# A change to a kernel

A Trainium2 kernel in Tile. Each change is traced through the code before it is run; then its result is given, and at the end why.

## The inputs

From the reference program:

~~~python
D_MODEL = 1024
BATCH = 1
SEQ = 512
DEPTH = 2
CHUNK = 64
N_MIXERS = 2
N_SB_LAYERS = (DEPTH + 1) // 2
N_RG_LAYERS = DEPTH // 2
SB_HEADS = 16
SB_HEAD_DIM = D_MODEL // SB_HEADS
Q_BLOCK = 128
RG_WIDTH = D_MODEL
RG_BLOCKS = 16
RG_BLOCK_DIM = RG_WIDTH // RG_BLOCKS
RG_CONV = 4
RG_C = 8.0
D_FF = 4 * D_MODEL
EPS = 1e-6
kernel_name = 'hybrid_stickbreak_rglru_encoder'
_drawn_inputs = setup_inputs
def setup_inputs(seed: int = 0) -> dict:
    key = jax.random.key(seed)
    ks = jax.random.split(key, 20)
    f32 = jnp.float32
    res_scale = (2.0 * DEPTH) ** -0.5
    x = jax.random.normal(ks[0], (BATCH, SEQ, D_MODEL), f32)
    norm_mix = 1.0 + 0.02 * jax.random.normal(ks[1], (DEPTH, D_MODEL), f32)
    norm_mlp = 1.0 + 0.02 * jax.random.normal(ks[2], (DEPTH, D_MODEL), f32)
    mlp_w1 = jax.random.normal(ks[3], (DEPTH, D_MODEL, D_FF), f32) * D_MODEL ** -0.5
    mlp_w2 = jax.random.normal(ks[4], (DEPTH, D_FF, D_MODEL), f32) * (D_FF ** -0.5 * res_scale)
    sb_w_qkv = jax.random.normal(ks[5], (N_SB_LAYERS, D_MODEL, 3 * D_MODEL), f32) * D_MODEL ** -0.5
    sb_w_o = jax.random.normal(ks[6], (N_SB_LAYERS, D_MODEL, D_MODEL), f32) * (D_MODEL ** -0.5 * res_scale)
    rg_w_in = jax.random.normal(ks[7], (N_RG_LAYERS, D_MODEL, 2 * RG_WIDTH), f32) * D_MODEL ** -0.5
    rg_conv_w = jax.random.normal(ks[8], (N_RG_LAYERS, RG_CONV, RG_WIDTH), f32) * RG_CONV ** -0.5
    rg_conv_b = 0.01 * jax.random.normal(ks[9], (N_RG_LAYERS, RG_WIDTH), f32)
    rg_w_a = jax.random.normal(ks[10], (N_RG_LAYERS, RG_BLOCKS, RG_BLOCK_DIM, RG_BLOCK_DIM), f32) * RG_BLOCK_DIM ** -0.5
    rg_b_a = 0.01 * jax.random.normal(ks[11], (N_RG_LAYERS, RG_WIDTH), f32)
    rg_w_x = jax.random.normal(ks[12], (N_RG_LAYERS, RG_BLOCKS, RG_BLOCK_DIM, RG_BLOCK_DIM), f32) * RG_BLOCK_DIM ** -0.5
    rg_b_x = 0.01 * jax.random.normal(ks[13], (N_RG_LAYERS, RG_WIDTH), f32)
    u = jax.random.uniform(ks[14], (N_RG_LAYERS, RG_WIDTH), f32, 0.9, 0.999)
    s = u ** (1.0 / RG_C)
    rg_lambda = jnp.log(s) - jnp.log1p(-s)
    rg_w_o = jax.random.normal(ks[15], (N_RG_LAYERS, RG_WIDTH, D_MODEL), f32) * (RG_WIDTH ** -0.5 * res_scale)
    norm_final = 1.0 + 0.02 * jax.random.normal(ks[16], (D_MODEL,), f32)
    return {'x': x, 'norm_mix': norm_mix, 'norm_mlp': norm_mlp, 'mlp_w1': mlp_w1, 'mlp_w2': mlp_w2,
            'sb_w_qkv': sb_w_qkv, 'sb_w_o': sb_w_o, 'rg_w_in': rg_w_in, 'rg_conv_w': rg_conv_w,
            'rg_conv_b': rg_conv_b, 'rg_w_a': rg_w_a, 'rg_b_a': rg_b_a, 'rg_w_x': rg_w_x,
            'rg_b_x': rg_b_x, 'rg_lambda': rg_lambda, 'rg_w_o': rg_w_o, 'norm_final': norm_final}
def setup_inputs(seed=0):
    import zlib
    import numpy as np
    out = dict(_drawn_inputs(seed))
    spreads = {}
    factors = {'norm_mix': 4.687,
     'norm_mlp': 3.514,
     'rg_conv_b': 13.136,
     'rg_b_a': 64.0,
     'rg_b_x': 51.19,
     'norm_final': 8.1}
    for name, (base, spread) in spreads.items():
        noise = np.random.default_rng([zlib.crc32(name.encode()), seed]).standard_normal(out[name].shape)
        drawn = base * np.exp(spread * noise) if base else spread * noise
        out[name] = __import__('jax').numpy.asarray(drawn.astype(out[name].dtype))
    for name, factor in factors.items():
        out[name] = (out[name] * factor).astype(out[name].dtype)
    return out
~~~

## The kernel

This version passes the check below. Parts that the changes do not touch are left out, as marked.

~~~python
from contextlib import ExitStack, nullcontext
from itertools import chain, count, islice
import numpy as np
import concourse.bass as bass
import concourse.tile as tile
from concourse import mybir
from concourse.masks import make_identity
from concourse._compat import with_exitstack
F32 = mybir.dt.float32
F32R = mybir.dt.float32r
AF = mybir.ActivationFunctionType
ALU = mybir.AluOpType
PSUM = bass.MemoryType.PSUM
P = 128
S = 512
D = 1024
C = D // P
# ... lines 18 to 30 left out
CUT = 2
# ... lines 32 to 36 left out
SUMS = 5
# ... lines 38 to 56 left out
):
    nc = tc.nc
    V, A, G, PE = nc.vector, nc.scalar, nc.gpsimd, nc.tensor
    const = ctx.enter_context(tc.tile_pool(name="const", bufs=1))
    wpool = ctx.enter_context(tc.tile_pool(name="wpool", bufs=4))
    work = ctx.enter_context(tc.tile_pool(name="work", bufs=2))
    psum = ctx.enter_context(tc.tile_pool(name="psum", bufs=2, space=PSUM))
    TAGS = ("acc", "acc", "t", "t", "o", "o")
    turn = [0]
    def bank(tag=None):
        if tag is None:
            tag = TAGS[turn[0] % len(TAGS)]
            turn[0] += 1
        return psum.tile([P, S], F32, tag=tag, name=f"ps_{tag}")
    def f(ap):
        return ap.bitcast(F32)
# ... lines 73 to 82 left out
    A.activation(work.tile([P, 1], F32, tag="rt", name="early"), eps_t, AF.Sqrt)
# ... lines 84 to 95 left out
        A.activation(r, ps, AF.Sqrt, bias=eps_t, scale=1.0 / D)
        V.reciprocal(r, r)
        return r
    class Squares:
        def __init__(self):
            self.acc = work.tile([P, S], F32, tag="ssq", name="ssq", bufs=1)
            self.begun = False
        def chunk(self, c, xc, last=None, pool=None, e=V):
# ... lines 104 to 127 left out
    def slab_parts(src, cuts):
        raw = wpool.tile([P, C, P], F32, tag="raw", name="raw", bufs=3)
        wh = wpool.tile([P, C, P], F32R, tag="wh", name="wh")
        wl = wpool.tile([P, C, P], F32R, tag="wl", name="wl")
# ... lines 132 to 134 left out
        def part(i):
            k = slice(*cuts[i : i + 2])
            A.copy(wh[:, k, :], raw[:, k, :])
            V.tensor_tensor(wl[:, k, :], raw[:, k, :], f(wh[:, k, :]), ALU.subtract)
# ... lines 139 to 142 left out
    def slab(src, cut=1, ks=range(C)):
        raws = rawpools[next(loads) % len(rawpools)]
        raw = raws.tile([P, C, P], F32, tag="raw", name="raw", bufs=3 if raws is wpool else 1)
# ... lines 146 to 148 left out
        wh = pool.tile([P, C, P], F32R, tag="wh", name="wh")
        wl = pool.tile([P, C, P], F32R, tag="wl", name="wl")
# ... lines 151 to 160 left out
    def three(ps, ah, al, wh, wl, start, stop):
        PE.matmul(ps, wh, ah, start=start, stop=False)
        PE.matmul(ps, wl, ah, start=False, stop=False)
        PE.matmul(ps, wh, al, start=False, stop=stop)
    def dense(src, ah, al, tag=None, halves=None, ks=range(C), ps=None):
        wh, wl = halves or slab(src, ks=ks)
        ps = bank(tag) if ps is None else ps
# ... lines 168 to 170 left out
    def beside(ws, ah, al, pss, at, ks=range(C)):
# ... lines 172 to 182 left out
    def softplus():
        ab, pp, den, s1, s2, pl, _, _ = lams.values()
# ... lines 185 to 207 left out
    NB = S // P
# ... lines 209 to 215 left out
    with ExitStack() as actx:
        hp = actx.enter_context(tc.tile_pool(name="hp", bufs=2))
        sp = actx.enter_context(tc.tile_pool(name="sp", bufs=1))
        later = sp.tile([P, S], F32, tag="later", name="later")
# ... lines 220 to 276 left out
        def qk_steps(i, pair, then, halves=None, tag="acc"):
# ... lines 278 to 288 left out
        for _ in range(WARM):
# ... lines 290 to 293 left out
        first = [bank("acc") for _ in range(2)]
        sums = work.tile([P, S], F32, tag="ssq", name="ssq", bufs=1)
# ... lines 296 to 353 left out
        def v_steps(m, tags=("acc",) * NB):
            if m:
                ws = [slab(w_v[m, i], CUT) for i in range(2)]
            else:
                ws = [u[:2] for u in parts[4:]]
# ... lines 359 to 362 left out
            ws = [[t.rearrange("p (k two) f -> p k (two f)", two=2) for t in u] for u in ws]
# ... lines 364 to 409 left out
        class Spread:
            def __init__(self, tiles, k0):
                self.tiles = [t.rearrange("p (k f) -> p k f", f=P) for t in tiles]
                self.k0 = k0
# ... lines 414 to 416 left out
        def late_slab(c, k0, tags):
            raw = wpool.tile([P, C, P], F32, tag="raw", name="raw", bufs=3)
# ... lines 419 to 428 left out
        turns = [0]
        def score_steps(pair):
            for j in range(2):
                for qb in range(NB):
# ... lines 433 to 438 left out
                    keep = home_tile("keep", 4, "keep")
# ... lines 440 to 463 left out
        def low():
            pair, o = lows.pop()
            V.tensor_tensor(bl[:, pair, :], o, f(bh[:, pair, :]), ALU.subtract)
        def value_steps(pair):
            po, ready, left = {}, {}, {}
            o = None
            def turn(j, kb):
# ... lines 471 to 489 left out
            def times(j, kb):
                nonlocal o
                if o is None:
                    o = home_tile("osum", 1, "osum")
                if kb == 0:
                    po[j] = bank("o")
                mh, ml, q0 = ready[j, kb]
                vt = v[pair // 2, kb][:, pair % 2 * 2 + j, :]
                PE.matmul(po[j][:, q0:], vt, mh, start=kb == 0, stop=False)
                PE.matmul(po[j][:, q0:], vt, ml, start=False, stop=kb == NB - 1)
                if kb == NB - 1:
                    tmp = hp.tile([HD, S], F32, tag="otmp", name="otmp", bufs=1)
                    A.copy(tmp, po[j][HD:, :])
                    V.tensor_tensor(o[half[j], :], po[j][:HD, :], tmp, ALU.add)
            order = [(j, kb) for j in range(2) for kb in range(NB)]
# ... lines 505 to 553 left out
        steps = chain(*(g for g, _ in fill))
        n_fill = sum(n for _, n in fill)
        due = sorted(
            (start + i * span / n, x, i)
            for x, (gen, n, start, span) in enumerate(chains) for i in range(n)
        )
        done = 0
        for i in range(n_fill):
# ... lines 562 to 566 left out
            if i == LATE:
# ... lines 568 to 570 left out
                for c in early:
                    G.tensor_tensor(x[c], x[c], early[c], ALU.add)
            next(steps)
            if i in (SUMS, BROAD):
                next(inv)
            if i == LATE // 2:
                soft.send(marks["keep"])
            while done < len(due) and due[done][0] < i + 1:
                next(chains[due[done][1]][0])
                done += 1
        for _, x, _ in due[done:]:
            next(chains[x][0])
        for gen in (steps, *(c[0] for c in chains)):
            assert next(gen, None) is None
        for c in range(C - 1):
            for _ in so_more(c, C - 1):
# ... lines 587 to 589 left out
        x.append(home_tile(*HOMES[7], "x"))
        nc.sync.dma_start(out=x[7], in_=xT[:, 7, :])
    def add_x(c, ps):
        V.tensor_tensor(x[c], x[c], ps, ALU.add)
    def residual(srcs, gname, begun={}, ready={}):
        for c in range(C):
            add_x(c, begun[c][0] if c in begun else dense(srcs[c], bh, bl, halves=ready.get(c)))
            halves(gname, c, x[c])
    residual(w_so, "mlp0", so, so_next)
# ... lines 599 to 604 stand in the diff
            "P5": (5, "b11", "b12", "V", 3, False),
            "P6": (3, "b11", "b22", "X", 1, True),
            "P3": (4, "b22", None, "V", 1, False),
            "P7": (6, "b12", "b22", "X", 3, True),
            "P2": (1, "b21", None, "W", 0, False),
            "P4": (2, "b11", "b21", "X", 2, False),
        }
        SOURCES = {"b11": (0, 0), "b12": (0, 1), "b21": (1, 0), "b22": (1, 1)}
# ... lines 613 to 618 stand in the diff
            ]
            self.begun, self.a = set(), {}
            self.turns = count()
            self.blocks = ExitStack()
            self.bp = self.blocks.enter_context(tc.tile_pool(name=f"blocks{layer}", bufs=2))
            self.u, self.lows, self.s3, self.slots = {}, {}, [], None
            self.s41 = self.bp.tile([P, C // 2, S], F32R, tag="s41", name="s41", bufs=1)
        def y(self, t, h):
            return self.c[t // 2 * 2 + h][:, t % 2, :]
        def bank(self):
            tag = self.BANKS[next(self.turns) % 8]
            return bank("acc" if tag == "a" else tag)
        def u_tile(self, p):
            if p not in self.u:
# ... lines 633 to 639 stand in the diff
                ws = [slab(w_m1[self.layer, i]) for i in range(2)]
                beside(ws, xgh, xgl, self.first, {})
            if self.first:
                ps = self.first.pop(0)
            else:
                ps = dense(w_m1[self.layer, c], xgh, xgl, ps=self.bank())
            p, i, a = c // 4, c % 4 // 2, c % 2
            t = self.u_tile(p)[:, i, 1:3, :] if a else self.u_tile(p)[:, i, 0:4:3, :]
            A.activation(t, ps.rearrange("p (h n) -> p h n", h=2), AF.Relu)
            self.square(t)
        def places(self, p):
            if p not in self.a:
                if p == 0:
                    self.a[p] = [
                        t.rearrange("p c s -> p (c s)")[:, : 14 * HS].rearrange(
# ... lines 655 to 658 left out
                else:
                    self.a[p] = [
                        self.bp.tile([P, 2, BLOCKS, HS], F32R, tag=t, name=t, bufs=1)
                        for t in ("sh", "sl")
                    ]
            return self.a[p]
# ... lines 665 to 679 stand in the diff
                c, ts = ((k, lo), (C // 2 + k, lo), (C // 2 + k, hi))[block]
                return xgh[:, c, ts], xgl[:, c, ts]
            if block == 3:
                return self.s2(k), self.lows[k][:, lo]
            if block == 6:
                return xgh[:, k, hi], self.lows[k][:, hi]
            ts = lo if block == 4 else hi
            return self.s41[:, k, ts], self.lows[C // 2 + k][:, ts]
        def s2(self, k):
            return (bh, bl)[k // 2][:, C - 1, k % 2 * HS : (k % 2 + 1) * HS]
        def sums_of_x(self, k):
            lo, hi = slice(0, HS), slice(HS, S)
# ... lines 692 to 700 stand in the diff
            V.tensor_tensor(v[:, lo], u[:, lo], v[:, lo], ALU.add)
        def low(self, c):
            n = len(self.lows)
            if n == 0:
                t = self.mp.tile([P, S], F32R, tag="low", name="low", bufs=1)
            else:
                tag, bufs = HOMES[0] if n % 2 else HOMES[C // 2]
                t = home.tile([P, S], F32R, tag=tag, name="low", bufs=bufs)
            self.lows[c] = t
            return t
        def halves_of_sums(self, k):
            lo, hi = slice(0, HS), slice(HS, S)
            u, v = x[k], x[C // 2 + k]
            if k % 2 == 0:
                self.s3.append(work.tile([P, S], F32R, tag="r", name="s3"))
            s3 = self.s3[-1][:, hi if k % 2 else lo]
            low = self.low(k)
            A.copy(self.s2(k), u[:, lo])
            V.tensor_tensor(low[:, lo], u[:, lo], f(self.s2(k)), ALU.subtract)
            A.copy(s3, u[:, hi])
            V.tensor_tensor(low[:, hi], u[:, hi], f(s3), ALU.subtract)
            low = self.low(C // 2 + k)
            A.copy(self.s41[:, k, :], v)
            V.tensor_tensor(low, v, f(self.s41[:, k, :]), ALU.subtract)
        def replace(self):
            for i, t in enumerate(self.s3):
                A.copy(xgh[:, 2 * i : 2 * i + 2, HS:], f(t).rearrange("p (k n) -> p k n", k=2))
        def slots_of(self, p):
            if p == 0:
                u = self.u_tile(p)
                return [u[:, :, j, :] for j in range(4)]
            tags = ("sq", "sq", "r", "r")
            return [
                work.tile([P, S], F32, tag=t, name="u").rearrange("p (i n) -> p i n", i=2) for t in tags
# ... lines 735 to 796 stand in the diff
        }
        FROM_UP = {
            (0, "b11"): (0, "b11"), (0, "b12"): (0, "b12"), (1, "b11"): (0, "b22"),
            (1, "b12"): (1, "b22"), (0, "b22"): (1, "b12"), (1, "b22"): (1, "b11"),
        }
        def units(self, sources, come_from):
            if self.slots is None:
                self.slots = {at: i for i, at in enumerate(come_from)}
            else:
                self.slots = {at: self.slots[old] for at, old in come_from.items()}
            return [{"src": src} for src in sources]
        def load(self, units, *ats):
            for g, tag in ats:
                t = self.bp.tile([P, 2, S], F32, tag=f"b{self.slots[g, tag]}", name=tag, bufs=1)
                nc.sync.dma_start(out=t.rearrange("p j n -> p (j n)"), in_=units[g]["src"](tag))
                units[g][tag] = t
        def from_up(self, q4):
            return self.units(
                [
                    lambda tag, p=p: w_up[self.layer, q4 - 1, p, *self.SOURCES[tag]].rearrange(
                        "p k n -> p (k n)"
                    )
                    for p in range(2)
                ],
                self.FROM_DOWN,
            )
        def from_down(self, q4):
            return self.units(
                [
                    lambda tag, g=g: w_dn[self.layer, q4, g, *self.SOURCES[tag]].rearrange(
                        "p j n -> p (j n)"
                    )
                    for g in range(2)
                ],
                self.FROM_UP,
            )
        def operand(self, raw, high=None, low=None):
            pool = wpools[next(slabs) % len(wpools)]
            wh = pool.tile([P, C, P], F32R, tag="wh", name="wh")
# ... lines 836 to 861 stand in the diff
            wh, wl = w
            for jj in range(2):
                h, l = (t[:, jj, block, ts] for t in self.a[g])
                first, last = new and g == jj == 0, g == jj == 1
                for n, (m, y) in enumerate(((h, wh), (h, wl), (l, wh))):
                    PE.matmul(
                        ps, m, y[:, jj, cols], start=first and n == 0,
                        stop=last and n == 2, skip_group_check=not new,
                    )
        def collect(self, name, i, ps, cols=slice(0, S)):
            out, less = self.PRODUCTS[name][4:]
            y = self.c[out][:, i, cols]
# ... lines 874 to 928 stand in the diff
                if c % 2:
# ... lines 930 to 935 stand in the diff
                if c in range(1, 5):
                    for n in range(2 * c - 2, 2 * c):
                        with tc.issue_after(self.squares.ins):
                            self.sq.chunk(n, x[n], e=V)
# ... lines 940 to 972 stand in the diff
        dram = mctx.enter_context(tc.tile_pool(name="dram", bufs=1, space=bass.MemoryType.DRAM))
        away = dram.tile([P, C, S], F32, tag="away", name="away")
        squares = Squares()
        last = {}
        def feature(c, tag):
            pt = bank(tag)
            for t in range(NB):
                PE.transpose(
                    pt[:, t * P : (t + 1) * P], mlp.y(t, c // 4)[:, c % 4 * P : (c % 4 + 1) * P],
# ... lines 982 to 984 left out
            last["low"] = halves("mix1", c, x[c])
        def end(ws, xs):
            for i in range(2):
                for g in range(2):
                    mlp.times("P4", g, i, ws[g], xs[i], False)
                mlp.collect("P4", i, xs[i])
                if i == 0:
                    for c in range(4, C):
                        feature(c, "zzoo"[c - 4])
                        squares.chunk(c, x[c], e=G)
        def between(c):
            nc.sync.dma_start(out=away[:, c, :], in_=x[c])
            if c == C - 1:
                soft.send(mlp.ready)
        def back():
            for c in range(C):
# ... lines 1001 to 1007 stand in the diff
            {
                1: lambda: [feature(c, "z") for c in range(2)],
                2: lambda: [feature(c, "o") for c in range(2, 4)],
            },
            (*range(4, C), *range(4)),
        )
        behind[0] = last["low"].ins
        third = slab(w_in[C + 2])
        behind[0] = None
        sq = squares
        with tc.tile_pool(name="squares", bufs=4) as pool:
            for c in range(4):
                sq.chunk(c, x[c], last["low"], pool)
# ... lines 1021 to 1024 left out
    with ExitStack() as rctx:
# ... lines 1026 to 1028 left out
        for i in range(2):
            t = rp1.tile([P, 2, P], F32, tag=f"graw{i}", name=f"graw{i}")
            G.memset(t, 0.0)
            graws.append(t)
        def gate_weights(c):
            raw = graws[c % 2]
            for j in range(2):
                a = slice(j * HD, (j + 1) * HD)
                nc.sync.dma_start(out=raw[a, :, a], in_=w_gate[a, c])
            wh = rp2.tile([P, 2, P], F32R, tag="gh", name="gh", bufs=3)
            wl = rp2.tile([P, 2, P], F32R, tag="gl", name="gl", bufs=3)
            A.copy(wh, raw)
            V.tensor_tensor(wl, raw, f(wh), ALU.subtract)
# ... lines 1042 to 1045 left out
        def after(act):
            return tc.issue_after(act.ins) if act is not None else nullcontext()
        xc, aa, om, z, hs, gin, gw = ({} for _ in range(7))
        TURNS = ["acc", "acc", "t", "t", "o", *("acc", "acc", "t", "t") * 3]
        turns = [0, 0]
        first = [*begin]
# ... lines 1052 to 1054 left out
        def dense_in(i):
            adding[0] = turns[0] >= 6
            if r is None:
                first.append(bank("t"))
                beside([third], xgh, xgl, first[2:], {4: norm})
# ... lines 1060 to 1064 left out
        def conv(c):
# ... lines 1066 to 1082 left out
            high = A.copy(xch, x0)
            low = V.tensor_tensor(xcl, x0, f(xch), ALU.subtract)
# ... lines 1085 to 1158 left out
    with ExitStack() as mctx:
        lp = mctx.enter_context(tc.tile_pool(name="last", bufs=1))
        mlp = Mlp(mctx, 1)
        def between(c):
# ... lines 1163 to 1165 left out
            for h in range(2):
                pt = mlp.bank()
                for i in range(4):
                    PE.transpose(
                        pt[:, i * P : (i + 1) * P], x[4 * h + i][:, t * P : (t + 1) * P], ident
                    )
                A.copy(mlp.y(t, h), pt)
                mlp.begun.add((t // 2 * 2 + h, t % 2))
        gb = []
        def factors():
            for h in range(2):
                gb.append(home_tile(*HOMES[h], "gb"))
# ... lines 1178 to 1180 left out
        A.activation(lp.tile([P, 1], F32, tag="rt", name="early"), eps_t, AF.Sqrt)
        ss = lp.tile([P, NB, 3], F32, tag="ss", name="ss")
        bias = lp.tile([P, NB], F32, tag="bias", name="bias")
        def square(t, h, i, cols=slice(0, S), end=False):
            junk = work.tile([P, S], F32, tag="sq", name="junk")
            A.activation(
                junk[:, cols], mlp.y(t, h)[:, cols], AF.Square, accum_out=ss[:, t, i : i + 1]
            )
            if not end:
                A.activation(
                    bias[:, t : t + 1], ss[:, t, i : i + 1], AF.Identity,
                    bias=bias[:, t : t + 1] if i else eps_t, scale=1.0 / D,
                )
        def scaled(t, h, cols=slice(0, S)):
            y = mlp.y(t, h)[:, cols]
            G.tensor_tensor(y, y, gb[h][:, cols], ALU.mult)
        def finish(t, h, i, cut=None, last=None):
            ts = slice(t * P, (t + 1) * P)
            rt = work.tile([P, 1], F32, tag="rt", name="rt")
            A.activation(rt, ss[:, t, i : i + 1], AF.Sqrt, bias=bias[:, t : t + 1], scale=1.0 / D)
            V.reciprocal(rt, rt)
            done, y = mlp.y(t, 1 - h), mlp.y(t, h)
            A.activation(done, done, AF.Copy, scale=rt)
            nc.sync.dma_start(out=out[ts, (1 - h) * S : (2 - h) * S], in_=done)
            with tc.issue_after(last.ins) if last else nullcontext():
                V.scalar_tensor_tensor(
                    y[:, cut:], y[:, cut:], rt, gb[h][:, cut:],
                    ALU.mult, ALU.mult,
                )
            if cut:
                V.tensor_scalar(y[:, :cut], y[:, :cut], rt, None, ALU.mult)
            nc.sync.dma_start(out=out[ts, h * S : (h + 1) * S], in_=y)
        def end(ws, xs):
            for t in range(2):
# ... lines 1215 to 1221 stand in the diff
            for g in range(2):
                mlp.times("P4", g, 0, ws[g], xs[0], False)
            mlp.collect("P4", 0, xs[0])
            square(2, 0, 1, end=True)
            finish(2, 0, 1)
            mlp.collect("P4", 1, xs[1])
            for i in range(2):
                cols = slice(i * HS, (i + 1) * HS)
                ps = mlp.bank()[:, :HS]
                for g in range(2):
                    mlp.times("P4", g, 1, ws[g], ps, True, cols)
                mlp.collect("P4", 1, ps, cols)
                square(3, 0, 1 + i, cols, end=i == 1)
                if i == 0:
# ... lines 1236 to 1242 stand in the diff
    ("mix0", C), ("mix1", C), ("mlp0", C), ("mlp1", C), ("conv", 4 * C),
    ("conv_b", C), ("b_a", C), ("b_x", C), ("lam", C),
):
    COLS[_name] = (_n, _w)
    _n += _w
# ... lines 1248 to 1253 left out
def kernel(**inputs):
# ... lines 1255 to 1287 left out
    args = [
        nc.dram_tensor(f"in_{k}", a.shape, mybir.dt.from_np(a.dtype), kind="ExternalInput").ap()
        for k, a in arrays.items()
    ]
    args.append(nc.dram_tensor("out_0", (S, D), F32, kind="ExternalOutput").ap())
# ... lines 1293 to 1296 left out
~~~

## The check

Each version is built for the chip and then run in the instruction-level simulator with its race detector on. The run must end, and the outputs must be finite and agree with the reference within bounds. A version can fail by a data race, a semaphore race, a deadlock, NaN or inf, wrong values, a read of memory that it has not written, or a refusal by the build. The simulator fills memory that was never written with NaN and refuses most reads of bytes that still belong to an earlier tile. Tile gives a tile its slot at its first write; tiles of one tag take their slots in the order in which the code first writes them, while other ready work may be reordered; a deadlock over slots is found when the kernel is built.

## Change 1, to the kernel above

~~~diff
--- before.py
+++ after.py
@@ -599,6 +599,19 @@
     NQ = DFF // D
     HS = S // 2
     BLOCKS = 7
+    class Ordered:
+        def __init__(self, e):
+            self.e, self.on, self.prev = e, False, None
+        def __getattr__(self, name):
+            def do(*args, **kwargs):
+                with tc.issue_after(self.prev.ins) if self.prev else nullcontext():
+                    ins = getattr(self.e, name)(*args, **kwargs)
+                if self.on:
+                    self.prev = ins
+                return ins
+            return do
+        def turn(self, on):
+            self.on, self.prev = on, None
     class Mlp:
         PRODUCTS = {
             "P1": (0, "b11", None, "X", 0, False),
@@ -613,6 +626,7 @@
         BANKS = "oottaazz"
         def __init__(self, ctx, layer):
             self.layer, self.sq, self.first = layer, Squares(), None
+            self.V, self.A = Ordered(V), Ordered(A)
             self.mp = ctx.enter_context(tc.tile_pool(name=f"mlp{layer}", bufs=2))
             self.c = [
                 self.mp.tile([P, 2, S], F32, tag=f"c{i}", name=f"c{i}", bufs=1) for i in range(4)
@@ -633,7 +647,7 @@
                 self.u[p] = self.mp.tile([P, 2, 4, HS], F32, tag="u", name="u", bufs=1)
             return self.u[p]
         def square(self, t):
-            self.squares = A.activation(t, t, AF.Square)
+            self.squares = self.A.activation(t, t, AF.Square)
         def squared(self, c):
             if self.first is None:
                 self.first = [self.bank() for _ in range(2)]
@@ -665,15 +679,15 @@
         def split(self, p, i, of, to):
             h, l = (t[:, i, to, :] for t in self.places(p))
             u = self.u[p][:, i, of, :]
-            self.high = A.copy(h, u)
-            self.ready = V.tensor_tensor(l, u, f(h), ALU.subtract)
+            self.high = self.A.copy(h, u)
+            self.ready = self.V.tensor_tensor(l, u, f(h), ALU.subtract)
         SUMS = (
             (2, 3, 2, ALU.subtract), (3, 0, 3, ALU.subtract), (0, 2, 0, ALU.subtract), (1, 0, 1, ALU.add),
         )
         def sums(self, p, i):
             u = self.u[p]
             for out, x, y, op in self.SUMS:
-                self.last_sum = V.tensor_tensor(u[:, i, out, :], u[:, i, x, :], u[:, i, y, :], op)
+                self.last_sum = self.V.tensor_tensor(u[:, i, out, :], u[:, i, x, :], u[:, i, y, :], op)
         def xa(self, block, k):
             lo, hi = slice(0, HS), slice(HS, S)
             if block in (0, 1, 2):
@@ -692,9 +706,9 @@
             u, v = x[k], x[C // 2 + k]
             for c in (k, C // 2 + k):
                 g = col(f"mlp{self.layer}")[:, c : c + 1]
-                with tc.issue_after(self.high.ins):
+                with tc.issue_after(self.cut_high.ins):
                     A.activation(x[c], x[c], AF.Identity, scale=g)
-            with tc.issue_after(self.ready.ins):
+            with tc.issue_after(self.cut.ins):
                 V.tensor_tensor(v[:, hi], u[:, hi], v[:, hi], ALU.subtract)
             V.tensor_tensor(u[:, hi], u[:, lo], u[:, hi], ALU.subtract)
             V.tensor_tensor(u[:, lo], v[:, hi], u[:, lo], ALU.subtract)
@@ -735,62 +749,22 @@
             ]
         def split_slot(self, p, t, to):
             h, l = (a[:, :, to, :] for a in self.places(p))
-            self.high = A.copy(h, t)
-            self.ready = V.tensor_tensor(l, t, f(h), ALU.subtract)
-        def up(self, q4, p, unit, far):
-            us = self.slots_of(p)
-            banks = {}
-            for name in ("P1", "P5", "P6", "P3", "P7", "P2", "P4"):
-                w = [t.rearrange("p j n -> p (j n)") for t in self.block(unit, name, far)]
-                w = [t.rearrange("p (k n) -> p k n", n=2 * P) for t in w]
-                block, _, _, to, *_ = self.PRODUCTS[name]
-                new = to not in banks
-                if new:
-                    banks[to] = self.bank()
-                ps = banks[to]
-                for i in range(2):
-                    for k in range(C // 2):
-                        h, l = self.xa(block, k)
-                        wh, wl = (t[:, k, i * P : (i + 1) * P] for t in w)
-                        for n, (m, y) in enumerate(((wh, h), (wl, h), (wh, l))):
-                            PE.matmul(
-                                ps[:, i * HS : (i + 1) * HS], m, y,
-                                start=new and i == k == n == 0,
-                                stop=i == 1 and k == C // 2 - 1 and n == 2,
-                                skip_group_check=not new,
-                            )
-                three = ps.rearrange("p (i n) -> p i n", i=2)
-                with tc.high_priority():
-                    wait = {"P1": 0, "P6": 1, "P5": 2, "P7": 3}.get(name)
-                    if wait is not None:
-                        A.copy(us[wait], three)
-                    done, x, y, op = {
-                        "P3": (1, three, us[1], ALU.subtract),
-                        "P7": (2, us[2], us[3], ALU.subtract),
-                        "P2": (0, us[0], three, ALU.add),
-                        "P4": (3, three, None, None),
-                    }.get(name, (None,) * 4)
-                    if done is None:
-                        continue
-                    t = us[done]
-                    if op:
-                        V.tensor_tensor(t, x, y, op)
-                    A.activation(t, t if op else three, AF.Relu)
-                    self.square(t)
-                    if p and name != "P4":
-                        self.split_slot(p, t, done)
-                    elif name == "P2":
-                        self.split(p, slice(0, 2), slice(0, 3), slice(0, 3))
-            with tc.high_priority():
-                if p == 0:
-                    self.sums(p, slice(0, 2))
-                    for i in range(2):
-                        self.split(p, i, slice(0, 4), slice(3, 7))
-                    return
-                for out, x, y, op in self.SUMS:
-                    self.last_sum = V.tensor_tensor(us[out], us[x], us[y], op)
-                for j in (2, 0, 1, 3):
-                    self.split_slot(p, us[j], 3 + j)
+            self.A.copy(h, t)
+            self.V.tensor_tensor(l, t, f(h), ALU.subtract)
+        def up(self, name, w, ps, new):
+            block = self.PRODUCTS[name][0]
+            w = [t.rearrange("p j (k n) -> p (j k) n", n=2 * P) for t in w]
+            for i in range(2):
+                for k in range(C // 2):
+                    h, l = self.xa(block, k)
+                    wh, wl = (t[:, k, i * P : (i + 1) * P] for t in w)
+                    for n, (m, y) in enumerate(((wh, h), (wl, h), (wh, l))):
+                        PE.matmul(
+                            ps[:, i * HS : (i + 1) * HS], m, y,
+                            start=new and i == k == n == 0,
+                            stop=i == 1 and k == C // 2 - 1 and n == 2,
+                            skip_group_check=not new,
+                        )
         FROM_DOWN = {
             (0, "b11"): (0, "b22"), (0, "b12"): (1, "b22"), (0, "b22"): (0, "b12"),
             (1, "b11"): (1, "b12"), (1, "b12"): (0, "b11"), (1, "b22"): (1, "b11"),
@@ -836,26 +810,32 @@
             wl = pool.tile([P, C, P], F32R, tag="wl", name="wl")
             wh, wl = (t.rearrange("p (j k) f -> p j (k f)", j=2) for t in (wh, wl))
             with tc.issue_after(high.ins) if high else nullcontext():
-                A.copy(wh, raw)
+                self.cut_high = self.A.copy(wh, raw)
             with tc.issue_after(low.ins) if low else nullcontext():
-                self.cut = V.tensor_tensor(wl, raw, f(wh), ALU.subtract)
+                self.cut = self.V.tensor_tensor(wl, raw, f(wh), ALU.subtract)
             return wh, wl
-        def block(self, unit, name, far, ahead=None, high=None, low=None):
-            _, b, to, *_ = self.PRODUCTS[name]
+        def source(self, unit, name):
+            b = self.PRODUCTS[name][1]
             if b == "b21":
                 t = wpool.tile([P, C, P], F32, tag="raw", name="raw", bufs=3)
                 t = t.rearrange("p (j k) f -> p j (k f)", j=2)
                 nc.sync.dma_start(out=t.rearrange("p j n -> p (j n)"), in_=unit["src"](b))
                 unit[b] = t
-            raw = unit[b]
-            if to and name in far:
+            return unit[b]
+        def added(self, unit, name, ahead=None):
+            _, b, to, *_ = self.PRODUCTS[name]
+            if name in self.FAR:
                 G.dma_start(
-                    out=raw.rearrange("p j n -> p (j n)"), in_=unit["src"](to), accum_op=ALU.add
+                    out=unit[b].rearrange("p j n -> p (j n)"), in_=unit["src"](to), accum_op=ALU.add
                 )
             elif to:
                 with tc.issue_after(ahead.ins) if ahead else nullcontext():
-                    self.sum = V.tensor_tensor(raw, raw, unit[to], ALU.add)
+                    self.V.tensor_tensor(unit[b], unit[b], unit[to], ALU.add)
+        def block(self, unit, name, ahead=None, high=None, low=None):
+            raw = self.source(unit, name)
+            self.added(unit, name, ahead)
             return self.operand(raw, high, low)
+        FAR = "P7", "P4"
         def times(self, name, g, i, w, ps, new, cols=slice(0, S)):
             block = self.PRODUCTS[name][0]
             ts = slice(i * P, (i + 1) * P)
@@ -874,55 +854,162 @@
             t = NB * less + out // 2 * 2 + i
             scale = self.rr[:, t : t + 1]
             if (out, i) in self.begun:
-                self.added = V.scalar_tensor_tensor(y, ps, scale, y, ALU.mult, ALU.add)
+                self.gained = self.V.scalar_tensor_tensor(y, ps, scale, y, ALU.mult, ALU.add)
             else:
                 self.begun.add((out, i))
                 A.activation(y, ps, AF.Identity, scale=scale)
         ORDERS = {
             "first": "P1 0 P5 0 P2 0 P1 1 P5 1 P6 0 P6 1 P3 0 P3 1 P7 0 P7 1 P2 1 P4 0 P4 1",
             "mid": "P1 0 P5 0 P1 1 P2 0 P5 1 P6 0 P6 1 P3 0 P3 1 P7 0 P7 1 P2 1 P4 0 P4 1",
-            "last": "P1 0 P5 0 P2 0 P1 1 P2 1 P5 1 P6 0 P6 1 P3 0 P3 1 P7 0 P7 1 P4 0 P4 1",
+            "last": "P1 0 P5 0 P1 1 P2 0 P5 1 P2 1 P6 0 P6 1 P3 0 P3 1 P7 0 P7 1 P4 0 P4 1",
         }
-        def down(self, q4, units, far, end=None, then={}):
-            sums, last_cut, ws, cuts = {}, {}, {}, []
-            order = self.ORDERS["last" if end and self.layer else "mid" if q4 else "first"].split()
-            order = [(name, int(g)) for name, g in zip(order[::2], order[1::2])]
-            def product(name, g, w=None, held=()):
-                w = w or self.block(units[g], name, far, *held)
+        def order(self, kind):
+            order = self.ORDERS[kind].split()
+            return [(name, int(g)) for name, g in zip(order[::2], order[1::2])]
+        def part(self, sums, name, g, w):
+            to = self.PRODUCTS[name][3]
+            if to not in sums:
+                sums[to] = [self.bank() for _ in range(2)]
+            for i in range(2):
+                self.times(name, g, i, w, sums[to][i], name in ("P1", "P5", "P2"))
+        def down(self, units, then):
+            sums = {}
+            for n, (name, g) in enumerate(self.order("first")):
+                held = {
+                    3: (self.last_sum, self.squares, self.last_sum),
+                    4: (self.ahead[1], *self.ahead),
+                }.get(n, ())
+                self.part(sums, name, g, self.block(units[g], name, *held))
+                if g:
+                    for i in range(2):
+                        self.collect(name, i, sums[self.PRODUCTS[name][3]][i])
+                for x in then.get(n, ()):
+                    x()
+        UP = "P1", "P5", "P6", "P3", "P7", "P2", "P4"
+        STEPS = 28
+        def later(self, ups, end):
+            steps = []
+            for q4 in range(1, NQ):
+                kind = "last" if self.layer and q4 == NQ - 1 else "mid"
+                steps += [("up", q4, p, name) for p in range(2) for name in self.UP]
+                steps += [("down", q4, g, name) for name, g in self.order(kind)]
+            units, ws, sums, us = {("up", 1): ups}, {}, {}, {}
+            def unit(i):
+                kind, q4, g, _ = steps[i]
+                return units[kind, q4][g]
+            def add(i):
+                if i < len(steps) and steps[i][3] in ("P5", "P6"):
+                    self.added(unit(i), steps[i][3])
+            def make(i):
+                if i >= len(steps):
+                    return
+                name = steps[i][3]
+                ws[i] = self.operand(self.source(unit(i), name))
+                for before, x in (("P5", "P7"), ("P6", "P4")):
+                    if name == before:
+                        self.added(unit(i), x)
+            def prepare(i):
+                if i < len(steps) and steps[i][0] == "up" and steps[i][3] == "P7":
+                    return
+                if i - 1 in range(len(steps)) and i - 1 not in ws and i > 2:
+                    make(i - 1)
+                make(i)
+                add(i + 1)
+            def load(i):
+                q4, at = i // self.STEPS + 1, i % self.STEPS
+                if at == 0:
+                    self.turns = count(4)
+                    self.u.clear()
+                    del self.a[1]
+                elif at == 4:
+                    units["down", q4] = self.from_down(q4)
+                    self.load(units["down", q4], (0, "b11"), (0, "b12"), (1, "b11"))
+                elif at == 11:
+                    self.load(units["down", q4], (1, "b12"), (0, "b22"), (1, "b22"))
+                elif at == 14 and q4 == NQ - 1:
+                    end.ready()
+                elif at == 22 and q4 < NQ - 1:
+                    units["up", q4 + 1] = self.from_up(q4 + 1)
+                    self.load(units["up", q4 + 1], (0, "b11"), (0, "b12"), (0, "b22"), (1, "b11"))
+                elif at == 25 and q4 < NQ - 1:
+                    self.load(units["up", q4 + 1], (1, "b12"), (1, "b22"))
+            def leave(i):
+                ahead = i + 4
+                if i < 0:
+                    return prepare(ahead)
+                kind, q4, p, name = steps[i]
+                at = sums[kind, q4, p if kind == "up" else 0]
+                bank = at[self.PRODUCTS[name][3]]
+                if kind == "down":
+                    if p:
+                        for n in range(2):
+                            self.collect(name, n, bank[n])
+                    for _ in range(2 if i % self.STEPS == 16 else 1):
+                        if waiting:
+                            self.split_slot(*waiting.pop(0))
+                    return prepare(ahead)
+                u, three = us[p], bank.rearrange("p (i n) -> p i n", i=2)
+                keep = {"P1": 0, "P6": 1, "P5": 2, "P7": 3}.get(name)
+                if keep is not None:
+                    self.A.copy(u[keep], three)
+                done, x, y, op = {
+                    "P3": (1, three, u[1], ALU.subtract),
+                    "P7": (2, u[2], u[3], ALU.subtract),
+                    "P2": (0, u[0], three, ALU.add),
+                    "P4": (3, three, None, None),
+                }.get(name, (None,) * 4)
+                if op:
+                    self.V.tensor_tensor(u[done], x, y, op)
+                if name == "P4":
+                    self.A.activation(u[3], three, AF.Relu)
+                    self.square(u[3])
+                    if p:
+                        for to, a, b, how in self.SUMS:
+                            self.V.tensor_tensor(u[to], u[a], u[b], how)
+                prepare(ahead)
+                if op:
+                    self.A.activation(u[done], u[done], AF.Relu)
+                    self.square(u[done])
+                    if p:
+                        self.split_slot(p, u[done], done)
+                    elif name == "P2":
+                        self.split(p, slice(0, 2), slice(0, 3), slice(0, 3))
+                elif name == "P4" and p:
+                    self.split_slot(p, u[2], 5)
+                    waiting[:] = [(p, u[j], 3 + j) for j in (0, 1, 3)]
+                elif name == "P4":
+                    self.sums(p, slice(0, 2))
+                elif name == "P1" and p:
+                    for n in range(2):
+                        self.split(0, n, slice(0, 4), slice(3, 7))
+            waiting = []
+            make(0)
+            add(1)
+            make(1)
+            add(2)
+            make(2)
+            for e in (self.V, self.A):
+                e.turn(True)
+            for i, (kind, q4, g, name) in enumerate(steps):
+                load(i)
+                leave(i - 1)
+                if i == len(steps) - 2:
+                    break
+                if kind == "down":
+                    self.part(sums.setdefault((kind, q4, 0), {}), name, g, ws.pop(i))
+                    continue
+                if name == "P1":
+                    us[g] = self.slots_of(g)
+                banks = sums.setdefault((kind, q4, g), {})
                 to = self.PRODUCTS[name][3]
-                new = name in ("P1", "P5", "P2")
-                if to not in sums:
-                    sums[to] = [self.bank() for _ in range(2)]
-                for i in range(2):
-                    self.times(name, g, i, w, sums[to][i], new)
-                if g:
-                    first = {"P2": self.sum, "P5": last_cut.get("P6")}.get(name) if ws else None
-                    with tc.issue_after(first.ins) if first else nullcontext():
-                        for i in range(2):
-                            self.collect(name, i, sums[to][i])
-            if end is None:
-                for n, at in enumerate(order):
-                    product(*at, held=((), (), (self.last_sum, self.squares, self.last_sum),
-                                       *((self.ready, self.high, self.ready),) * 2)[n] if n < 5 else ())
-                    for x in then.get(n, ()):
-                        x()
-                return
-            def prepare(name, g):
-                ahead = cuts[-2] if len(cuts) > 1 else None
-                if (name, g) == ("P5", 1):
-                    ahead = self.ready
-                ws[name, g] = self.block(units[g], name, far, ahead)
-                cuts.append(self.cut)
-                last_cut[name] = self.cut
-            for at in order[:3]:
-                prepare(*at)
-            for at, ahead in zip(order[:-2], (*order[3:], None)):
-                if ahead:
-                    prepare(*ahead)
-                product(*at, ws.pop(at))
-            end([ws["P4", g] for g in range(2)], sums["X"])
-        FAR_UP, FAR_DOWN = ('P7', 'P4'), ('P7', 'P4')
-        def quarters(self, between, far, end):
+                new = to not in banks
+                if new:
+                    banks[to] = self.bank()
+                self.up(name, ws.pop(i), banks[to], new)
+            for e in (self.V, self.A):
+                e.turn(False)
+            end([ws[len(steps) - 2 + g] for g in range(2)], sums["down", NQ - 1, 0]["X"])
+        def quarters(self, between, end):
             for c in range(C):
                 self.squared(c)
                 p, i = c // 4, c % 4 // 2
@@ -930,6 +1017,7 @@
                     self.split(p, i, slice(0, 3), slice(0, 3))
                     self.sums(p, i)
                     self.split(p, i, slice(0, 4), slice(3, 7))
+                    self.ahead = self.high, self.ready
                 if c == 0:
                     units = self.from_down(0)
                     self.load(units, *self.FROM_UP)
@@ -940,33 +1028,20 @@
                 if c == C - 2:
                     self.rr = self.sq.inv_squares(self.bank())
                 between(c)
-            for q4 in range(NQ):
-                self.turns = count(4 if q4 else 2)
-                if q4:
-                    self.u.clear()
-                    del self.a[1]
-                    ups = units
-                    self.up(q4, 0, ups[0], self.FAR_UP)
-                    units = self.from_down(q4)
-                    self.load(units, (0, "b11"), (0, "b12"), (1, "b11"))
-                    self.up(q4, 1, ups[1], self.FAR_UP)
-                    self.load(units, (1, "b12"), (0, "b22"), (1, "b22"))
-                if q4 == NQ - 1:
-                    end.ready()
-                    self.down(q4, units, far, end)
-                    break
-                ups = []
-                def first(q4=q4, ups=ups):
-                    ups += self.from_up(q4 + 1)
-                    self.load(ups, (0, "b11"), (0, "b12"), (0, "b22"), (1, "b11"))
-                then = {10: [first]}
-                if q4 == 0:
-                    for k in range(C // 2):
-                        then[k + 2] = [lambda k=k: self.sums_of_x(k), lambda k=k: self.halves_of_sums(k)]
-                    then[7] = [self.replace]
-                self.down(q4, units, self.FAR_DOWN, then=then)
-                units = ups
-                self.load(units, (1, "b12"), (1, "b22"))
+            self.turns = count(2)
+            ups = []
+            def first():
+                ups[:] = self.from_up(1)
+                self.load(ups, (0, "b11"), (0, "b12"), (0, "b22"), (1, "b11"))
+            then = {
+                k + 4: [lambda k=k: self.sums_of_x(k), lambda k=k: self.halves_of_sums(k)]
+                for k in range(C // 2)
+            }
+            then[9] = [self.replace]
+            then[10] = [first]
+            self.down(units, then)
+            self.load(ups, (1, "b12"), (1, "b22"))
+            self.later(ups, end)
             self.blocks.close()
     with ExitStack() as mctx:
         mlp = Mlp(mctx, 0)
@@ -1001,7 +1076,7 @@
                 x[c] = home_tile(*HOMES[c], "x")
                 nc.sync.dma_start(out=x[c], in_=away[:, c, :])
         end.ready = back
-        mlp.quarters(between, ("P7", "P4"), end)
+        mlp.quarters(between, end)
         begin = [bank("acc") for _ in range(2)]
         beside(
             [slab(w_in[C + i]) for i in range(2)], xgh, xgl, begin,
@@ -1215,7 +1290,7 @@
                 square(t, 0, 0)
                 scaled(t, 0)
                 square(t, 1, 1, end=True)
-                finish(t, 1, 1, last=mlp.added)
+                finish(t, 1, 1, last=mlp.gained)
             for t in range(2, 4):
                 square(t, 1, 0)
                 scaled(t, 1)
@@ -1236,7 +1311,7 @@
                     scaled(3, 0, cols)
             finish(3, 0, 2, HS)
         end.ready = factors
-        mlp.quarters(between, ("P7", "P4"), end)
+        mlp.quarters(between, end)
 COLS = {}
 _n = 0
 for _name, _w in (
~~~

### Trace

1. The hunks in order.
   - `Ordered` wraps an engine and chains its calls with `tc.issue_after`.
   - `Mlp.__init__` gains `self.V` and `self.A`.
   - `square`, `split` and `sums` go through the wrappers.
   - `sums_of_x` is held behind `cut_high` and `cut`.
   - `split_slot` no longer sets `high` and `ready`. `up` becomes one product on a given bank.
   - `operand` records `cut_high`. `block` divides into `source`, `added` and `block`, with `FAR = "P7", "P4"`.
   - `collect` stores `gained`. ORDERS["last"] changes.
   - `down` serves quarter 0 only. `later` runs quarters 1 to 3 as one pipeline over slots `b0..b5`, tags `wh`, `wl`, `u`, `sh`, `sl`, `sq`, `r`, and all eight banks.
   - `quarters` sets `ahead` and moves the `then` entries from k+2 to k+4 and 7 to 9. Callers lose an argument, and `end` reads `mlp.gained`.

2. Names. `added` was an instruction and is now a method. Is it still read as an instruction? The only printed reader becomes `last=mlp.gained`, set in `collect`. `self.sum` goes, and its printed readers go with the old `down`. `soft.send(mlp.ready)` runs at `c == C - 1` after `split` has set `ready`. `self.ahead` is set in the odd-c branch before `down`. `cut_high` is set by the first `block`, before `then[4]`. In `leave`, the local `bank` shadows the outer function only there, where nothing calls it. `self.bank()` resolves the outer one.

3. Step table. NQ = 4, so `later` has 3 × 28 = 84 steps. Within a quarter, up p0 is at 0–6 (P1 P5 P6 P3 P7 P2 P4), p1 at 7–13, and down at 14–27.

4. Are operands always made before `ws.pop(i)`? Steps 0–2 are made beforehand. `leave(-1)` calls `prepare(3)`. `leave(0)` calls `prepare(4)`, an up P7, which returns. `leave(1)` calls `prepare(5)`, which makes 4 and then 5. `leave(2)` makes 6. Step 4 is therefore popped after being made at step 2. The middle behaves alike: 11 is made at step 9 and 23 at step 20. At the end, `leave(78)` and `leave(79)` make 82 and 83. `prepare(84)` finds 83 in `ws`, and `prepare(85)` fails the range test. The loop breaks at 82 with `ws[82]` and `ws[83]` in place for `end`.

5. Do the in-place block sums keep their order? P1 must read `b11` before P5 adds `b12`: `make(0)` then `add(1)`; later `prepare(7)` makes 7 and then calls `add(8)`. `make` of P5 then starts the accumulating DMA of `b22` into `b12`, after P5's add has read it. `add` of P6 puts `b22` into `b11`. `make` of P6 then accumulates `b21` for P4. In the mid down, g0 has P5 at 15 and its P6 add in `prepare(18)`; g1 has P1 made in `prepare(16)` and its P5 add in `prepare(17)`. In "last", P6 sits at 20 and 21, with adds in `prepare(19)` and `prepare(20)`. No sum runs twice. An accumulating DMA must not overlap another access to its bytes, as the Trainium skill's DMA page warns. Each is a tile access in code order, so Tile puts waits on it.

6. Is a block read before it is loaded? Down `b11` and `b12` of g0 load at step 4 and are first used at step 11 (`prepare(14)`). `(1,"b12")`, `(0,"b22")` and `(1,"b22")` load at 11; the first use is the P5 add for g1 at step 14. The next quarter's up blocks load at 22 and are used at step 25 (`prepare(28)`, which also runs `add(29)`); `(1,"b12")` and `(1,"b22")` load at 25, before step 32.

7. Does a load take a slot whose old tile is still to be read? That could be a slot deadlock. Step 4: old `(0,"b11")` is last read by P4, made at step 3; `(0,"b12")` by P7 at 2; `(0,"b22")` by P3 at 0. Step 11: `(1,"b22")` at 7, `(1,"b12")` at 9, `(1,"b11")` at 10. Step 22 takes old `(0,"b22")`, `(1,"b22")`, `(0,"b12")` and `(1,"b12")`, last read at steps 18, 19, 20 and 21. Step 25 takes old `(0,"b11")` at 23 and `(1,"b11")` at 24. Every release is earlier in code.

8. `wh` and `wl` have four buffers in `wpool`; how many operands live? When `make(k)` runs at step k-3, k-3 to k-1 are unread, and k is the fourth. Step k-4's matmuls have already been issued. The printed lines do not give the length of `wpools`, but the old `down` also kept four live. The slot taken belongs to a read earlier in code.

9. PSUM. `count(4)` gives up p0 a, a, z and up p1 z, o, o; then down X t t, V a a, W z z. Down V reaches `a` at 15, after p0's readers end with `leave(6)`. W reaches `z` at 17, after `leave(13)`. The next quarter takes `a` at 28, V's last collect being `leave(22)`; `z` at 33 follows P2's collect at 26 at the latest. Could a later matmul accumulate into X before a partial sum is read? `leave(i - 1)` precedes product i in code: P1 of step 0 is copied at step 1 and P6 accumulates at step 2; P7's X is copied at 5 and P4 writes at 6. In "last", P7 1 is collected by `leave(81)` before `end` adds P4. Tile orders two engines within one bank, which the PSUM page's collision rule requires.

10. Are the blocks `a[g]` written before they are read? For p0, blocks 0–2 are split at `leave(5)`, sums run at `leave(6)`, and blocks 3–6 are split at `leave(7)`, before step 14. For p1, blocks 0–2 are split as each slot is done and block 5 at `leave(13)`; 3, 4 and 6 come at `leave(14)`, `leave(15)` and `leave(16)`. Their readers are step 18 for block 5, then 20, 22 and 24. In "last" they are 18, 21, 23 and 25. `del self.a[1]` at 28 follows the last `times` at 27; the new `sh` and `sl` appear at `leave(38)`.

11. Scratch tiles. `u` is rewritten at `leave(28)`, its last split being `leave(7)`. The p1 slots are first written as us[0], us[2], us[1], us[3], so within tag `sq` (0, 1) and tag `r` (2, 3) they keep order, two buffers each. `s3`, also tag `r`, is freed by `replace` at n = 9.

12. Can the chains deadlock? Each edge goes from an earlier call to a later one on the same engine. Steps 5 to 11 show slot and data waits pointing backward too, so no cycle forms. The `ready` call at step 70 reuses `HOMES` after step 69's matmuls, the last readers of `lows`. The moved `sums_of_x` calls still precede step 0 of `later`.

13. Legality. `"p j (k n) -> p (j k) n"` on a [128, 2, 512] view has j stride 512 and k stride 256 with two k, so it merges to [128, 4, 256] just as the two former views did. No new dtype or GpSimd access to PSUM appears.

14. No fault is established. The riskiest access is the next blocks' load into reused `b` slots at steps 22 and 25; `prepare(ahead)` with `ahead = i + 4` closes it by making the old operands first. The remaining risk lies in unprinted lines and in the long issue chains. The forecast is that the version passes.

Verdict before the run: it passes the check (chance of passing: 82 in 100).

### Result

The version passed the check.

## Why change 1 passed

A near version read memory that it had not written, or went out of bounds:

~~~text
RuntimeError: Attempt to read data for sbuf tensor sh_4231 (id: 652) accessed memory that's potentially conflicting with
  - sh_3393 (line 675, id: 554)
~~~

From that version to this one:

~~~diff
--- before.py
+++ after.py
@@ -965,6 +965,6 @@
                     self.square(u[3])
                     if p:
-                        for out, x, y, op in self.SUMS:
-                            self.V.tensor_tensor(u[out], u[x], u[y], op)
+                        for to, a, b, how in self.SUMS:
+                            self.V.tensor_tensor(u[to], u[a], u[b], how)
                 prepare(ahead)
                 if op:
~~~

The easiest break is in `leave`, at up P4 with p = 1. There `"P4": (3, three, None, None)` leaves `op` as None. The later `if op:` must still find None, so that `elif name == "P4" and p:` runs `self.split_slot(p, u[2], 5)` and fills `waiting` with blocks 3, 4 and 6.

`for to, a, b, how in self.SUMS:` keeps `op` intact. Python loop targets are ordinary locals, a rule of the code's language.

In the near version the loop was `for out, x, y, op in self.SUMS`. The last row of `SUMS` ends in `ALU.add`, so `op` came out truthy. The `if op:` branch then ran Relu and square on `u[3]` again and called `split_slot(p, u[done], done)` with `done` = 3. Blocks 4, 5 and 6 of the new `sh` and `sl` were not written.

The message reports that a read of `sh_4231` met bytes of the earlier `sh_3393`; tag `sh` has `bufs=1`. It does not name the reading instruction. Likely it is P5 of g = 1, down step 18, which takes block 5. The checker's rule against reading an earlier tile's bytes decides the case.

The trace in hindsight. The forecast was right. Step 10 decided it: block 5 at `leave(13)`, then 3, 4 and 6 at `leave(14)` to `leave(16)`, ahead of readers at 18, 20, 22 and 24. It assumed that the `elif` is reached. Step 2 looked at shadowing only for `bank`, and no step asked what the `SUMS` loop leaves in `op`; step 14 ranked the `b` slots riskiest instead.

Step 12 is false in "step 69's matmuls, the last readers of `lows`". Step 69 is P4, block 2, which reads `xgh` and `xgl`. The last reader is P7, block 6, at step 67, still before the `ready` call at 70.

Step 8 rested on the unprinted `wpools`. The pass settles its doubt and that of the issue chains for the build and simulator; chip behaviour was not run.

To carry over. When straight code is folded into one function whose later branches test a local such as `op`, check that no loop between the assignment and the test reuses that name, then recount which blocks each branch writes before they are read.
